# A change to a kernel

A Trainium2 kernel in Tile. Each change is traced through the code before it is run; then its result is given, and at the end why.

## The inputs

From the reference program:

~~~python
D_MODEL = 1024
BATCH = 1
SEQ = 512
DEPTH = 2
CHUNK = 64
N_B_LAYERS = DEPTH // 2
N_A_LAYERS = DEPTH - N_B_LAYERS
SSM_EXPAND = 2
SSM_D_INNER = SSM_EXPAND * D_MODEL
SSM_HEAD_DIM = 64
SSM_HEADS = SSM_D_INNER // SSM_HEAD_DIM
SSM_GROUPS = 8
SSM_HEADS_PER_GROUP = SSM_HEADS // SSM_GROUPS
SSM_STATE = 128
SSM_CONV = 4
SSM_CONV_DIM = SSM_D_INNER + 2 * SSM_GROUPS * SSM_STATE
SSM_IN_DIM = 2 * SSM_D_INNER + 2 * SSM_GROUPS * SSM_STATE + SSM_HEADS
SSD_CHUNK = CHUNK
DT_MIN = 0.001
DT_MAX = 0.1
DIFF_HEAD_DIM = 64
DIFF_V_DIM = 2 * DIFF_HEAD_DIM
DIFF_HEADS = D_MODEL // DIFF_V_DIM
DIFF_WIDTH = DIFF_HEADS * DIFF_V_DIM
KV_DIM = DIFF_HEADS * 2 * DIFF_HEAD_DIM + DIFF_WIDTH
Q_BLOCK = 128
ALIBI_MAX_EXP = 8.0
EPS = 1e-5
kernel_name = "yoco_mamba2_diffattn_alibi_trunk"
_drawn_inputs = setup_inputs
def setup_inputs(seed: int = 0) -> dict:
    key = jax.random.key(seed)
    ks = jax.random.split(key, 18)
    f32 = jnp.float32
    def nrm(k, shape, scale):
        return jax.random.normal(k, shape, f32) * scale
    def gain(k, shape):
        return 1.0 + 0.05 * jax.random.normal(k, shape, f32)
    x = jax.random.normal(ks[0], (BATCH, SEQ, D_MODEL), f32)
    a_norm_g = gain(ks[1], (N_A_LAYERS, D_MODEL))
    a_w_in = nrm(ks[2], (N_A_LAYERS, D_MODEL, SSM_IN_DIM), D_MODEL ** -0.5)
    a_conv_w = nrm(ks[3], (N_A_LAYERS, SSM_CONV, SSM_CONV_DIM), SSM_CONV ** -0.5)
    a_conv_b = nrm(ks[4], (N_A_LAYERS, SSM_CONV_DIM), 0.01)
    u = jax.random.uniform(ks[5], (N_A_LAYERS, SSM_HEADS), f32)
    dt0 = jnp.exp(u * (math.log(DT_MAX) - math.log(DT_MIN)) + math.log(DT_MIN))
    a_dt_bias = dt0 + jnp.log(-jnp.expm1(-dt0))
    a_a_log = jnp.log(jax.random.uniform(ks[6], (N_A_LAYERS, SSM_HEADS), f32, 1.0, 16.0))
    a_d_skip = gain(ks[7], (N_A_LAYERS, SSM_HEADS))
    a_gate_norm_g = gain(ks[8], (N_A_LAYERS, SSM_D_INNER))
    a_w_out = nrm(ks[9], (N_A_LAYERS, SSM_D_INNER, D_MODEL), SSM_D_INNER ** -0.5)
    kv_norm_g = gain(ks[10], (D_MODEL,))
    w_kv = nrm(ks[11], (D_MODEL, KV_DIM), D_MODEL ** -0.5)
    b_norm_g = gain(ks[12], (N_B_LAYERS, D_MODEL))
    b_w_in = nrm(ks[13], (N_B_LAYERS, D_MODEL, 2 * DIFF_WIDTH), D_MODEL ** -0.5)
    b_lambda = nrm(ks[14], (N_B_LAYERS, 4, DIFF_HEAD_DIM), 0.1)
    b_sub_g = gain(ks[15], (N_B_LAYERS, DIFF_V_DIM))
    b_w_out = nrm(ks[16], (N_B_LAYERS, DIFF_WIDTH, D_MODEL), DIFF_WIDTH ** -0.5)
    final_norm_g = gain(ks[17], (D_MODEL,))
    return {"x": x, "a_norm_g": a_norm_g, "a_w_in": a_w_in, "a_conv_w": a_conv_w,
            "a_conv_b": a_conv_b, "a_dt_bias": a_dt_bias, "a_a_log": a_a_log,
            "a_d_skip": a_d_skip, "a_gate_norm_g": a_gate_norm_g, "a_w_out": a_w_out,
            "kv_norm_g": kv_norm_g, "w_kv": w_kv, "b_norm_g": b_norm_g, "b_w_in": b_w_in,
            "b_lambda": b_lambda, "b_sub_g": b_sub_g, "b_w_out": b_w_out,
            "final_norm_g": final_norm_g}
def setup_inputs(seed=0):
    import zlib
    import numpy as np
    out = dict(_drawn_inputs(seed))
    spreads = {}
    factors = {'a_conv_b': 5.005, 'kv_norm_g': 3.068, 'b_norm_g': 3.04, 'b_sub_g': 4.391}
    for name, (base, spread) in spreads.items():
        noise = np.random.default_rng([zlib.crc32(name.encode()), seed]).standard_normal(out[name].shape)
        drawn = base * np.exp(spread * noise) if base else spread * noise
        out[name] = __import__('jax').numpy.asarray(drawn.astype(out[name].dtype))
    for name, factor in factors.items():
        out[name] = (out[name] * factor).astype(out[name].dtype)
    return out
~~~

## The kernel

This version passes the check below.

~~~python
import math
from contextlib import ExitStack
import concourse.bass as bass
import concourse.tile as tile
from concourse import mybir
from concourse.masks import make_identity
from concourse._compat import with_exitstack
F32 = mybir.dt.float32
F32R = mybir.dt.float32r
I32 = mybir.dt.int32
AF = mybir.ActivationFunctionType
ALU = mybir.AluOpType
AX = mybir.AxisListType
PSUM = bass.MemoryType.PSUM
P = 128
S = 512
D = 1024
NT = S // P
KD = D // P
G = 8
R = 4
HD = 64
H = 32
NQ = 4
DH = 8
EPS = 1e-5
LAM0 = 0.8 - 0.6 * math.exp(-0.3)
BIG = 1e30
C_CW, C_CB, C_GA, C_GK, C_GB, C_GG, C_SG, C_DTB, C_AL = 0, 128, 160, 168, 176, 184, 200, 201, 202
N_PAR = 203
class Ordered:
    def __init__(self, tc, engine):
        self.tc, self.engine, self.on = tc, engine, False
    def __getattr__(self, name):
        op = getattr(self.engine, name)
        def call(*args, **kw):
            i = op(*args, **kw)
            if self.on:
                self.tc.keep_in_program_order(i)
            return i
        return call
@with_exitstack
def trunk(ctx, tc, x, x_t, par, w_dt, w_in, w_out, w_kvqg, w_bo, d_skip, lam_qk, fin_g, out):
    nc = tc.nc
    V, A, T = (Ordered(tc, e) for e in (nc.vector, nc.scalar, nc.tensor))
    GP = nc.gpsimd
    const = ctx.enter_context(tc.tile_pool(name="const", bufs=1))
    res = ctx.enter_context(tc.tile_pool(name="res", bufs=1))
    wp = ctx.enter_context(tc.tile_pool(name="wp", bufs=2))
    small = ctx.enter_context(tc.tile_pool(name="small", bufs=2))
    psum = ctx.enter_context(tc.tile_pool(name="psum", bufs=1, space=PSUM))
    def mm_bank(name):
        return psum.tile([P, 512], F32, tag="mm", name=name, bufs=4)
    turns = [0, 1]
    def ss_bank(name):
        turns[0] += 1
        tag = "mm" if turns[0] % turns[1] >= 3 else "ss"
        return psum.tile([P, 512], F32, tag=tag, name=name, bufs=3 if tag == "ss" else 4)
    def long_bank(name):
        return psum.tile([P, 512], F32, tag="long", name=name)
    order_a = "z0 g0 g1 z1 g2 g3 z2 g4 o0 g5 z3 g6 g7 o1 o2".split()
    segs = []
    order_b = "v0 k0 q0 t0 k1 q1 v1 t1 k2 q2 b0 v2 t2 k3 q3 v3 t3 b1 b2 b3".split()
    for it in order_a + ["p6", "p7"] + order_b:
        segs += [(it[0], int(it[1]), k) for k in range(2 if it[0] in "zgo" else 1)]
    prm = const.tile([P, N_PAR], F32, name="prm")
    nc.scalar.dma_start(prm[:], par)
    x_tok = res.tile([P, NT, D], F32, name="x_tok")
    ident = const.tile([P, P], F32, name="ident")
    make_identity(nc, ident)
    sg1 = const.tile([P, 1], F32, name="sg1")
    def source(seg):
        kind, a, b = seg
        if kind == "z":
            return w_in[a * 6 + b], [prm[:, C_GA + 4 * b + i:C_GA + 4 * b + i + 1] for i in range(4)]
        if kind == "g":
            return w_in[(a // 2) * 6 + 2 + (a % 2) * 2 + b], [prm[:, C_GA + 4 * b + i:C_GA + 4 * b + i + 1] for i in range(4)]
        if kind == "o":
            return w_out[a * 2 + b], [prm[:, C_GG + 4 * a + i:C_GG + 4 * a + i + 1] for i in range(4)]
        if kind == "p":
            return w_out[a], [prm[:, C_GG + 2 * a + i // 2:C_GG + 2 * a + i // 2 + 1] for i in range(4)]
        if kind == "v":
            return w_kvqg[4 + a], [prm[:, C_GK + i:C_GK + i + 1] for i in range(8)]
        if kind == "k":
            return w_kvqg[a], [prm[:, C_GK + i:C_GK + i + 1] for i in range(8)]
        if kind == "q":
            return w_kvqg[8 + a], [prm[:, C_GB + i:C_GB + i + 1] for i in range(8)]
        if kind == "t":
            return w_kvqg[12 + a], [prm[:, C_GB + i:C_GB + i + 1] for i in range(8)]
        return w_bo[a], [sg1[:, 0:1] for _ in range(4)]
    ready = {}
    fetched = [0]
    first = []
    def fetch(upto):
        while fetched[0] < min(upto, len(segs)):
            i = fetched[0]
            seg = segs[i]
            fetched[0] += 1
            src, gains = source(seg)
            nk = len(gains)
            w = 2048 // nk
            raw = wp.tile([P, nk, w], F32, tag="raw", name=f"raw{i}", bufs=2)
            hi = wp.tile([P, nk, w], F32R, tag="whi", name=f"whi{i}", bufs=2)
            lo = wp.tile([P, nk, w], F32R, tag="wlo", name=f"wlo{i}", bufs=2)
            def head(k):
                A.activation(hi[:, k, :], raw[:, k, :], AF.Copy, scale=gains[k])
            def rest(k):
                V.scalar_tensor_tensor(out=lo[:, k, :], in0=raw[:, k, :], scalar=gains[k],
                                       in1=hi[:, k, :].bitcast(F32), op0=ALU.mult, op1=ALU.subtract)
            if i == 0:
                for k in range(nk):
                    load_x(k)
                    nc.sync.dma_start(raw[:, k, :], src[:, k * w:(k + 1) * w])
                first.extend((head, rest))
            else:
                nc.sync.dma_start(raw.rearrange("p k n -> p (k n)"), src)
                for k in range(nk):
                    head(k)
                    rest(k)
            ready[seg] = (hi, lo)
    def use(seg):
        fetch(segs.index(seg) + 3)
        return ready.pop(seg)
    def mm3(ps, lhs, rhs, first, last):
        (lh, ll), (rh, rl) = lhs, rhs
        T.matmul(ps, lhsT=lh, rhs=rh, start=first, stop=False)
        T.matmul(ps, lhsT=lh, rhs=rl, start=False, stop=False)
        T.matmul(ps, lhsT=ll, rhs=rh, start=False, stop=last)
    def rsqrt(v, n, tag, bufs=2):
        y = small.tile([P, n], F32, tag=f"{tag}_y", name=f"{tag}_y", bufs=bufs)
        c = small.tile([P, n], F32, tag=f"{tag}_c", name=f"{tag}_c", bufs=bufs)
        iy = small.tile([P, n], I32, tag=f"{tag}_i", name=f"{tag}_i", bufs=bufs)
        V.tensor_scalar(out=iy, in0=v.bitcast(I32), scalar1=1, scalar2=None, op0=ALU.logical_shift_right)
        V.tensor_scalar(out=y.bitcast(I32), in0=iy, scalar1=-1.0, scalar2=float(0x5F3759DF), op0=ALU.mult, op1=ALU.add)
        for _ in range(3):
            V.scalar_tensor_tensor(out=c, in0=y, scalar=-0.5, in1=y, op0=ALU.mult, op1=ALU.mult)
            V.tensor_tensor(out=c, in0=c, in1=v, op=ALU.mult)
            V.scalar_tensor_tensor(out=y, in0=c, scalar=1.5, in1=y, op0=ALU.add, op1=ALU.mult)
        return y
    def rsqrt1(v26, tag, bufs=2):
        y = small.tile([P, 1], F32, tag=f"{tag}_y", name=f"{tag}_y", bufs=bufs)
        c = small.tile([P, 1], F32, tag=f"{tag}_c", name=f"{tag}_c", bufs=bufs)
        iy = small.tile([P, 1], I32, tag=f"{tag}_i", name=f"{tag}_i", bufs=bufs)
        V.tensor_scalar(out=iy, in0=v26.bitcast(I32), scalar1=1, scalar2=None, op0=ALU.logical_shift_right)
        V.tensor_scalar(out=y.bitcast(I32), in0=iy, scalar1=-1.0, scalar2=float(0x5F3759DF - 2 ** 31), op0=ALU.mult, op1=ALU.add)
        for a in (3.0, 12.0, 768.0):
            V.scalar_tensor_tensor(out=c, in0=y, scalar=v26, in1=y, op0=ALU.mult, op1=ALU.mult)
            V.scalar_tensor_tensor(out=y, in0=c, scalar=-a, in1=y, op0=ALU.add, op1=ALU.mult)
        return y
    def run(gen):
        for _ in gen:
            pass
    done = set()
    dense = [None]
    def fill(n):
        for _ in range(n):
            next(dense[0], None)
    def until(key):
        while key not in done:
            next(dense[0])
    def squares(ss, t):
        sq = small.tile([P, D], F32, tag="wide", name=f"sq{t}", bufs=2)
        A.activation(sq, x_tok[:, t, :], AF.Square, accum_out=ss[:, t:t + 1])
    def scales(tag, ss):
        V.tensor_scalar(out=ss, in0=ss, scalar1=1.0 / D, scalar2=EPS, op0=ALU.mult, op1=ALU.add)
        col = res.tile([P, NT], F32, tag="r_col", name=f"{tag}r_col")
        V.tensor_copy(col, rsqrt(ss, NT, "y"))
        w = small.tile([P, NT + 1, P], F32, tag="wide", name=f"{tag}diag", bufs=2)
        GP.memset(w[:, NT], 1.0)
        for t in range(NT):
            GP.tensor_tensor(out=w[:, t], in0=ident, in1=col[:, t:t + 1].to_broadcast([P, P]), op=ALU.mult)
        ps = long_bank(f"{tag}ps_r")
        T.matmul(ps, lhsT=w[:, NT], rhs=w[:, 0:NT].rearrange("p t n -> p (t n)"), start=True, stop=True)
        row = res.tile([P, S], F32, tag="r_row", name=f"{tag}r_row")
        A.copy(row, ps)
        return col, row
    def turn_rows(tag, t, xn, hh, hl):
        for b in range(2):
            ps = ss_bank(f"{tag}tp{t}_{b}")
            for i in range(4):
                k = 4 * b + i
                T.transpose(ps[:, i * P:(i + 1) * P], xn[:, k * P:(k + 1) * P], ident)
            psv = ps.rearrange("p (k n) -> p k n", n=P)
            oh = hh[:, 4 * b:4 * b + 4, t * P:(t + 1) * P]
            A.copy(oh, psv)
            V.tensor_tensor(out=hl[:, 4 * b:4 * b + 4, t * P:(t + 1) * P], in0=psv, in1=oh.bitcast(F32), op=ALU.subtract)
    def new_h(tag):
        return [res.tile([P, KD, S], F32R, tag=f"hT_{i}", name=f"{tag}_{i}") for i in ("hi", "lo")]
    def tok_mm(ps, t, b, w):
        tk = slice(t * P, (t + 1) * P)
        for k in range(4):
            kk = 4 * b + k
            mm3(ps, (hh[:, kk, tk], hl[:, kk, tk]), (w[0][:, k, :], w[1][:, k, :]), b == 0 and k == 0, b == 1 and k == 3)
            yield
    hh, hl = new_h("a")
    sctx = ExitStack()
    sm = sctx.enter_context(tc.tile_pool(name="setup", bufs=1))
    bctx = ExitStack()
    bp = bctx.enter_context(tc.tile_pool(name="bp", bufs=1))
    bp2 = bctx.enter_context(tc.tile_pool(name="bp2", bufs=2))
    zt = {}
    yT = {}
    conv_out = {}
    def z_out(j, t, ps):
        zs = bp2.tile([P, 512], F32, tag="zs", name=f"zs{j}_{t}", bufs=6)
        A.activation(zs, ps, AF.Silu, scale=r_col[:, t:t + 1])
        zt[j, t] = zs
    warm = ss_bank("warm")
    for i in range(24):
        T.transpose(warm[:, 0:P], ident, ident)
    xt = [bp2.tile([P, 2, S], F32, tag="yl", name=f"xt{i}", bufs=4) for i in range(4)]
    def load_x(k):
        nc.sync.dma_start(xt[k // 2][:, k % 2, :], x_t[:, k, :])
    def split_x(k):
        A.copy(hh[:, k, :], xt[k // 2][:, k % 2, :])
        V.tensor_tensor(out=hl[:, k, :], in0=xt[k // 2][:, k % 2, :], in1=hh[:, k, :].bitcast(F32), op=ALU.subtract)
    fetch(1)
    head, rest = first
    wh, wl = ready.pop(("z", 0, 0))
    for k in range(4, KD):
        load_x(k)
    pz0 = [mm_bank(f"pz0_{t}") for t in range(NT)]
    V.on = A.on = True
    for k in range(4):
        split_x(k)
        head(k)
        rest(k)
    V.on = A.on = False
    for k in range(4):
        for t in range(NT):
            tk = slice(t * P, (t + 1) * P)
            mm3(pz0[t], (hh[:, k, tk], hl[:, k, tk]), (wh[:, k, :], wl[:, k, :]), k == 0, False)
    for k in range(4, KD):
        split_x(k)
    fetch(2)
    for t in range(NT):
        nc.sync.dma_start(x_tok[:, t, :], x[t * P:(t + 1) * P, :])
    ss = sm.tile([P, NT], F32, name="ass")
    for t in range(NT):
        squares(ss, t)
    r_col, r_row = scales("a", ss)
    V.tensor_scalar(out=sg1, in0=prm[:, C_SG:C_SG + 1], scalar1=1.0 - LAM0, scalar2=None, op0=ALU.mult)
    dtw_raw = sm.tile([P, KD, H], F32, name="dtw_raw")
    nc.sync.dma_start(dtw_raw[:], w_dt)
    dwh = bp2.tile([P, KD, NQ, H], F32R, tag="yh", name="dwh", bufs=4)
    dwl = bp2.tile([P, KD, NQ, H], F32R, tag="yl", name="dwl", bufs=4)
    for k in range(KD):
        src = dtw_raw[:, k, :].unsqueeze(1).to_broadcast([P, NQ, H])
        gk = prm[:, C_GA + k:C_GA + k + 1]
        A.activation(dwh[:, k], src, AF.Copy, scale=gk)
        V.scalar_tensor_tensor(out=dwl[:, k], in0=src, scalar=gk, in1=dwh[:, k].bitcast(F32), op0=ALU.mult, op1=ALU.subtract)
    ps_dt = ss_bank("ps_dt")
    for k in range(KD):
        mm3(ps_dt, (dwh[:, k].rearrange("p c h -> p (c h)"), dwl[:, k].rearrange("p c h -> p (c h)")),
            (hh[:, k, :], hl[:, k, :]), k == 0, k == KD - 1)
    pre = sm.tile([P, P], F32, name="pre")
    for c in range(NQ):
        sl = slice(c * H, (c + 1) * H)
        V.tensor_tensor(out=pre[sl, :], in0=ps_dt[sl, c * P:(c + 1) * P], in1=r_row[sl, c * P:(c + 1) * P], op=ALU.mult)
    V.tensor_scalar(out=pre, in0=pre, scalar1=prm[:, C_DTB:C_DTB + 1], scalar2=None, op0=ALU.add)
    e1 = sm.tile([P, P], F32, name="e1")
    A.activation(e1, pre, AF.Abs)
    A.activation(e1, e1, AF.Exp, scale=-1.0)
    q1 = sm.tile([P, P], F32, name="q1")
    V.tensor_scalar(out=q1, in0=e1, scalar1=2.0, scalar2=None, op0=ALU.add)
    V.reciprocal(q1, q1)
    V.tensor_tensor(out=q1, in0=q1, in1=e1, op=ALU.mult)
    q2 = sm.tile([P, P], F32, name="q2")
    V.tensor_tensor(out=q2, in0=q1, in1=q1, op=ALU.mult)
    pl = sm.tile([P, P], F32, name="pl")
    V.tensor_scalar(out=pl, in0=q2, scalar1=2.0 / 17.0, scalar2=None, op0=ALU.mult)
    for m in (15, 13, 11, 9, 7, 5, 3):
        V.scalar_tensor_tensor(out=pl, in0=pl, scalar=2.0 / m, in1=q2, op0=ALU.add, op1=ALU.mult)
    V.scalar_tensor_tensor(out=pl, in0=pl, scalar=2.0, in1=q1, op0=ALU.add, op1=ALU.mult)
    dtp = sm.tile([P, P], F32, name="dtp")
    V.scalar_tensor_tensor(out=dtp, in0=pre, scalar=0.0, in1=pl, op0=ALU.max, op1=ALU.add)
    ea = sm.tile([P, 1], F32, name="ea")
    A.activation(ea, prm[:, C_AL:C_AL + 1], AF.Exp)
    adt = sm.tile([P, P], F32, name="adt")
    V.tensor_scalar(out=adt, in0=dtp, scalar1=ea, scalar2=-1.0, op0=ALU.mult, op1=ALU.mult)
    ones = sm.tile([P, P], F32, name="ones")
    GP.memset(ones, 1.0)
    acs = sm.tile([P, P], F32, name="acs")
    V.tensor_tensor_scan(out=acs, data0=ones, data1=adt, initial=0.0, op0=ALU.mult, op1=ALU.add)
    acs_d = tc.dram_tile([H, NQ, P], F32, name="acs_d")
    for c in range(NQ):
        nc.sync.dma_start(acs_d[:, c, :], acs[c * H:(c + 1) * H, :])
    toe = sm.tile([P, P], F32, name="toe")
    A.activation(toe, acs, AF.Exp, scale=-1.0, bias=acs[:, P - 1:P])
    dsk = const.tile([P, H], F32, name="dsk")
    nc.scalar.dma_start(dsk[:], d_skip.partition_broadcast(P))
    w0 = use(("z", 0, 1))
    for t in range(NT):
        run(tok_mm(pz0[t], t, 1, w0))
        z_out(0, t, pz0[t])
    ps_tt = ss_bank("ps_tt")
    for i, src in enumerate((dtp, acs, toe)):
        T.transpose(ps_tt[:, i * P:(i + 1) * P], src, ident)
    tok = const.tile([P, 4, NQ, H], F32, name="tok")
    V.tensor_copy(tok[:, 0:3].rearrange("p a c h -> p (a c h)"), ps_tt[:, 0:3 * P])
    A.activation(tok[:, 3], tok[:, 1], AF.Exp)
    dt_tok, acs_tok, toe_tok, eacs_tok = (tok[:, i] for i in range(4))
    def z_proj(j):
        pz = [mm_bank(f"pz{j}_{t}") for t in range(NT)]
        for b in range(2):
            w = use(("z", j, b))
            for t in range(NT):
                yield from tok_mm(pz[t], t, b, w)
                if b:
                    z_out(j, t, pz[t])
    def conv(ps, ft, name, bufs):
        xc = bp2.tile([P, S], F32, tag=f"xc_{name}", name=f"xc{ft}", bufs=bufs)
        cw = [prm[:, C_CW + 4 * ft + k:C_CW + 4 * ft + k + 1] for k in range(4)]
        u = small.tile([P, S], F32, tag="wide", name=f"u{ft}", bufs=2)
        V.tensor_tensor(out=u, in0=ps, in1=r_row, op=ALU.mult)
        A.activation(xc, u, AF.Identity, scale=cw[3], bias=prm[:, C_CB + ft:C_CB + ft + 1])
        for k in (2, 1, 0):
            d = 3 - k
            V.scalar_tensor_tensor(out=xc[:, d:], in0=u[:, :S - d], scalar=cw[k], in1=xc[:, d:], op0=ALU.mult, op1=ALU.add)
        A.activation(xc, xc, AF.Silu)
        return xc
    def group_proj(g):
        pg = [mm_bank(f"pg{g}_{i}") for i in range(4)]
        fts = [(16 + g, "b", 1), (24 + g, "c", 2), (2 * g, "x0", 1), (2 * g + 1, "x1", 1)]
        outs = []
        for b in range(2):
            wh, wl = use(("g", g, b))
            for i in range(4):
                cs = slice(i * P, (i + 1) * P)
                for k in range(4):
                    kk = 4 * b + k
                    mm3(pg[i], (wh[:, k, cs], wl[:, k, cs]), (hh[:, kk, :], hl[:, kk, :]),
                        b == 0 and k == 0, b == 1 and k == 3)
                    yield
                if b:
                    outs.append(conv(pg[i], *fts[i]))
        conv_out[g] = outs
    def out_mm(po, j, t, w):
        tk = slice(t * P, (t + 1) * P)
        for k in range(4):
            yh, yl = yT[2 * j + k // 2]
            mm3(po, (yh[:, k % 2, tk], yl[:, k % 2, tk]), (w[0][:, k, :], w[1][:, k, :]), k == 0, k == 3)
            yield
    def out_proj(j):
        for n in range(2):
            w = use(("o", j, n))
            ns = slice(n * 512, (n + 1) * 512)
            for t in range(NT):
                po = mm_bank(f"po{j}_{n}_{t}")
                yield from out_mm(po, j, t, w)
                V.tensor_tensor(out=x_tok[:, t, ns], in0=po, in1=x_tok[:, t, ns], op=ALU.add)
    def pair_mm(g, t, w):
        yh, yl = yT[g]
        tk = slice(t * P, (t + 1) * P)
        for n in range(2):
            ns = slice(n * 512, (n + 1) * 512)
            po = mm_bank(f"pp{g}_{n}_{t}")
            for k in range(2):
                mm3(po, (yh[:, k, tk], yl[:, k, tk]), (w[0][:, 2 * k + n, :], w[1][:, 2 * k + n, :]), k == 0, k == 1)
                yield
            V.tensor_tensor(out=x_tok[:, t, ns], in0=po, in1=x_tok[:, t, ns], op=ALU.add)
    def stream_a():
        for it in order_a[1:]:
            j = int(it[1])
            yield from {"z": z_proj, "g": group_proj, "o": out_proj}[it[0]](j)
            done.add(it)
        w = use(("p", 6, 0))
        for t in range(NT):
            yield from pair_mm(6, t, w)
        done.add("p6")
        while True:
            yield
    decs = {}
    def decays(j):
        for g in (2 * j, 2 * j + 1):
            hs = slice(R * g, R * g + R)
            dec = bp.tile([P, R, NQ, P], F32, tag="dec", name=f"dec{g}", bufs=2)
            nc.sync.dma_start(dec.rearrange("p h c l -> p (h c l)"),
                                acs_d[hs].rearrange("h c l -> (h c l)").partition_broadcast(P))
            een = small.tile([P, R, 2], F32, tag="een", name=f"een{g}")
            GP.tensor_copy(een, dec[:, :, 1:3, P - 1])
            for h in range(R):
                GP.tensor_tensor(out=dec[:, h], in0=dec[:, h], in1=acs_tok[:, :, R * g + h].unsqueeze(2).to_broadcast([P, NQ, P]), op=ALU.subtract)
                GP.affine_select(out=dec[:, h], in_=dec[:, h], compare_op=ALU.is_ge, fill=-BIG, base=0,
                                 pattern=[[0, NQ], [1, P]], channel_multiplier=-1)
            decs[g] = (dec, een)
        for g in (2 * j, 2 * j + 1):
            dec, een = decs[g]
            A.activation(een, een, AF.Exp)
            for h in range(0, R, 2):
                A.activation(dec[:, h:h + 2], dec[:, h:h + 2], AF.Exp)
    def ssd(g):
        bc, cc, x0, x1 = conv_out.pop(g)
        xc = (x0, x1)
        dec, een = decs.pop(g)
        hs = slice(R * g, R * g + R)
        pcb = long_bank(f"pcb{g}")
        for c in range(NQ):
            cs = slice(c * P, (c + 1) * P)
            T.matmul(pcb[:, cs], lhsT=bc[:, cs], rhs=cc[:, cs], start=True, stop=True)
        pbt = ss_bank(f"pbt{g}")
        for c in range(3):
            T.transpose(pbt[:, c * P:(c + 1) * P], bc[:, c * P:(c + 1) * P], ident)
        bt = bp.tile([P, 3, P], F32, tag="bt", name=f"bt{g}")
        A.copy(bt.rearrange("p c n -> p (c n)"), pbt[:, 0:3 * P])
        xdt = bp.tile([P, NQ, R, HD], F32, tag="xdt", name=f"xdt{g}")
        dx = bp.tile([P, NQ, R, HD], F32, tag="dx", name=f"dx{g}")
        for j in range(2):
            pxt = ss_bank(f"pxt{g}_{j}")
            for c in range(NQ):
                T.transpose(pxt[:, c * P:(c + 1) * P], xc[j][:, c * P:(c + 1) * P], ident)
            pv = pxt.rearrange("p (c h e) -> p c h e", h=2, e=HD)
            h2 = slice(R * g + 2 * j, R * g + 2 * j + 2)
            V.tensor_tensor(out=xdt[:, :, 2 * j:2 * j + 2, :], in0=pv, in1=dt_tok[:, :, h2].unsqueeze(3).to_broadcast([P, NQ, 2, HD]), op=ALU.mult)
            V.tensor_tensor(out=dx[:, :, 2 * j:2 * j + 2, :], in0=pv,
                            in1=dsk[:, h2].unsqueeze(1).unsqueeze(3).to_broadcast([P, NQ, 2, HD]), op=ALU.mult)
        xe = bp.tile([P, 3, R, HD], F32, tag="xe", name=f"xe{g}")
        for c in range(3):
            GP.tensor_tensor(out=xe[:, c], in0=xdt[:, c], in1=toe_tok[:, c, hs].unsqueeze(2).to_broadcast([P, R, HD]), op=ALU.mult)
        for h in range(R):
            V.tensor_tensor(out=dec[:, h], in0=dec[:, h], in1=pcb.rearrange("p (c l) -> p c l", l=P), op=ALU.mult)
        hst = bp.tile([P, 3, R, HD], F32, tag="hst", name=f"hst{g}")
        hsf = hst.rearrange("p c h e -> p c (h e)")
        psA = ss_bank(f"psA{g}")
        for c in range(2):
            T.matmul(psA[:, c * 256:(c + 1) * 256], lhsT=bt[:, c, :], rhs=xe[:, c].rearrange("p h e -> p (h e)"), start=True, stop=True)
        A.copy(hsf[:, 0], psA[:, 0:256])
        GP.tensor_tensor(out=hst[:, 1], in0=hst[:, 0], in1=een[:, :, 0:1].to_broadcast([P, R, HD]), op=ALU.mult)
        V.tensor_tensor(out=hsf[:, 1], in0=psA[:, 256:512], in1=hsf[:, 1], op=ALU.add)
        psB = ss_bank(f"psB{g}")
        T.matmul(psB[:, 0:256], lhsT=bt[:, 2, :], rhs=xe[:, 2].rearrange("p h e -> p (h e)"), start=True, stop=True)
        GP.tensor_tensor(out=hst[:, 2], in0=hst[:, 1], in1=een[:, :, 1:2].to_broadcast([P, R, HD]), op=ALU.mult)
        V.tensor_tensor(out=hsf[:, 2], in0=psB[:, 0:256], in1=hsf[:, 2], op=ALU.add)
        ss4 = small.tile([P, NQ], F32, tag="ss4", name=f"ss4{g}")
        tmp = bp.tile([P, NQ, R, HD], F32, tag="tmp", name=f"tmp{g}")
        pyd = []
        for q in range(2):
            pyd.append(ss_bank(f"pyd{g}_{q}"))
            for c in (2 * q, 2 * q + 1):
                for h in range(R):
                    o = (c % 2) * 256 + h * HD
                    T.matmul(pyd[q][:, o:o + HD], lhsT=dec[:, h, c, :], rhs=xdt[:, c, h, :], start=True, stop=True)
            dq = dx[:, 2 * q:2 * q + 2].rearrange("p c h e -> p c (h e)")
            V.tensor_tensor(out=dq, in0=pyd[q].rearrange("p (c e) -> p c e", c=2), in1=dq, op=ALU.add)
        if g % 2 and g < G - 1:
            decays((g + 1) // 2)
        po1 = ss_bank(f"po1{g}")
        T.matmul(po1[:, 256:512], lhsT=cc[:, P:2 * P], rhs=hsf[:, 0], start=True, stop=True)
        po2 = ss_bank(f"po2{g}")
        for c in (2, 3):
            T.matmul(po2[:, (c - 2) * 256:(c - 1) * 256], lhsT=cc[:, c * P:(c + 1) * P], rhs=hsf[:, c - 1], start=True, stop=True)
        V.tensor_tensor(out=tmp[:, 1], in0=po1[:, 256:512].rearrange("p (h e) -> p h e", e=HD),
                        in1=eacs_tok[:, 1, hs].unsqueeze(2).to_broadcast([P, R, HD]), op=ALU.mult)
        V.tensor_tensor(out=tmp[:, 2:4], in0=po2.rearrange("p (c h e) -> p c h e", h=R, e=HD),
                        in1=eacs_tok[:, 2:4, hs].unsqueeze(3).to_broadcast([P, 2, R, HD]), op=ALU.mult)
        zo = (g % 2) * 256
        u = dx.rearrange("p c h e -> p c (h e)")
        tm = tmp.rearrange("p c h e -> p c (h e)")
        for c in range(NQ):
            if c:
                GP.tensor_tensor(out=u[:, c], in0=u[:, c], in1=tm[:, c], op=ALU.add)
            V.tensor_tensor(out=u[:, c], in0=u[:, c], in1=zt[g // 2, c][:, zo:zo + 256], op=ALU.mult)
            A.activation(tm[:, c], u[:, c], AF.Square, accum_out=ss4[:, c:c + 1])
        v4 = small.tile([P, NQ], F32, tag="v4", name=f"v4{g}")
        V.tensor_scalar(out=v4, in0=ss4, scalar1=1.0 / 256.0, scalar2=EPS, op0=ALU.mult, op1=ALU.add)
        r4 = rsqrt(v4, NQ, "y")
        for c in range(NQ):
            A.activation(tm[:, c], u[:, c], AF.Copy, scale=r4[:, c:c + 1])
        yh = bp2.tile([P, 2, S], F32R, tag="yh", name=f"yh{g}", bufs=4)
        yl = bp2.tile([P, 2, S], F32R, tag="yl", name=f"yl{g}", bufs=4)
        for j in range(2):
            pyt = ss_bank(f"pyt{g}_{j}")
            for c in range(NQ):
                T.transpose(pyt[:, c * P:(c + 1) * P], tm[:, c, j * P:(j + 1) * P], ident)
            A.copy(yh[:, j, :], pyt)
            V.tensor_tensor(out=yl[:, j, :], in0=pyt, in1=yh[:, j, :].bitcast(F32), op=ALU.subtract)
        yT[g] = (yh, yl)
    decays(0)
    dense[0] = stream_a()
    for g in range(G):
        until(f"g{g}")
        ssd(g)
    until("p6")
    hh, hl = new_h("b")
    done.clear()
    w7 = use(("p", 7, 0))
    ss = small.tile([P, NT], F32, tag="bss", name="bss", bufs=1)
    for t in range(NT):
        run(pair_mm(7, t, w7))
        turn_rows("b", t, x_tok[:, t], hh, hl)
        squares(ss, t)
    r_col, r_row = scales("b", ss)
    bctx.close()
    sctx.close()
    turns[:] = [0, 4]
    cp = ctx.enter_context(tc.tile_pool(name="cp", bufs=1))
    cp2 = ctx.enter_context(tc.tile_pool(name="cp2", bufs=2))
    v_sb = cp.tile([P, NT, D], F32, name="v_sb")
    def v_proj(n):
        wh, wl = use(("v", n, 0))
        cs = slice(n * 256, (n + 1) * 256)
        for t in range(NT):
            pv = mm_bank(f"pv{n}_{t}")
            tk = slice(t * P, (t + 1) * P)
            for k in range(KD):
                mm3(pv[:, 0:256], (hh[:, k, tk], hl[:, k, tk]), (wh[:, k, :], wl[:, k, :]), k == 0, k == KD - 1)
                yield
            A.activation(v_sb[:, t, cs], pv[:, 0:256], AF.Copy, scale=r_col[:, t:t + 1])
    lq = small.tile([P, 4, 64], F32, tag="wide", name="lq", bufs=2)
    nc.scalar.dma_start(lq.rearrange("p a d -> p (a d)"), lam_qk.rearrange("a d -> (a d)").partition_broadcast(P))
    lqv = lq.rearrange("p (a b) d -> p a b d", b=2)
    lp = small.tile([P, 2, 64], F32, name="lp", bufs=1)
    V.tensor_tensor(out=lp, in0=lqv[:, :, 0], in1=lqv[:, :, 1], op=ALU.mult)
    ls = small.tile([P, 2], F32, name="ls", bufs=1)
    V.reduce_sum(ls, lp, axis=AX.X)
    A.activation(ls, ls, AF.Exp)
    nlam = small.tile([P, 1], F32, name="nlam", bufs=1)
    V.scalar_tensor_tensor(out=nlam, in0=ls[:, 1:2], scalar=-LAM0, in1=ls[:, 0:1], op0=ALU.add, op1=ALU.subtract)
    disti = cp2.tile([P, S], I32, tag="og", name="disti", bufs=1)
    GP.iota(disti, pattern=[[-1, S]], base=S - P, channel_multiplier=1)
    dist = cp.tile([P, S], F32, name="dist")
    V.tensor_copy(dist, disti)
    A.activation(dist, dist, AF.Abs)
    GP.memset(dist[0:64, S - 64:S], BIG)
    kT, qT, gT, oT = {}, {}, {}, {}
    def feat_proj(kind, p):
        wh, wl = use((kind, p, 0))
        pf = [mm_bank(f"p{kind}{p}_{i}") for i in range(2)]
        for i in range(2):
            cs = slice(i * P, (i + 1) * P)
            for k in range(KD):
                mm3(pf[i], (wh[:, k, cs], wl[:, k, cs]), (hh[:, k, :], hl[:, k, :]), k == 0, k == KD - 1)
                yield
            h = 2 * p + i
            u = small.tile([P, S], F32, tag="wide", name=f"{kind}u{h}", bufs=2)
            V.tensor_tensor(out=u, in0=pf[i], in1=r_row, op=ALU.mult)
            if kind == "t":
                gt = cp2.tile([P, S], F32, tag="gt", name=f"gt{h}", bufs=4)
                A.activation(gt, u, AF.Silu)
                gT[h] = gt
            else:
                a = cp2.tile([P, S], F32R, tag="far" if kind == "k" else "qh", name=f"{kind}h{h}", bufs=2)
                b = cp2.tile([P, S], F32R, tag="kl" if kind == "k" else "far", name=f"{kind}l{h}", bufs=2)
                A.copy(a, u)
                V.tensor_tensor(out=b, in0=u, in1=a.bitcast(F32), op=ALU.subtract)
                two = cp2.tile([P, 2, S], F32R, tag=f"{kind}2", name=f"{kind}2{h}", bufs=2)
                for m in range(2):
                    own, far = slice(64 * m, 64 * m + 64), slice(64 - 64 * m, 128 - 64 * m)
                    nc.sync.dma_start(two[own, m, :].bitcast(F32), a[own, :].bitcast(F32))
                    nc.sync.dma_start(two[far, m, :].bitcast(F32), (a if kind == "k" else b)[own, :].bitcast(F32))
                (kT if kind == "k" else qT)[h] = (two, a if kind == "q" else b)
    def bo_mm(pb, w, h, t, n):
        oh, ol = oT[h]
        tk = slice(t * P, (t + 1) * P)
        k = h % 2
        mm3(pb, (oh[:, tk], ol[:, tk]), (w[0][:, 2 * k + n, :], w[1][:, 2 * k + n, :]), k == 0 and h < DH - 2, k == 1 and (h < DH - 4 or h == DH - 1))
    def b_out(p):
        w = use(("b", p, 0))
        for t in range(NT):
            for n in range(2):
                ns = slice(n * 512, (n + 1) * 512)
                pb = mm_bank(f"pb{p}_{t}_{n}")
                for k in range(2):
                    bo_mm(pb, w, 2 * p + k, t, n)
                    yield
                V.tensor_tensor(out=x_tok[:, t, ns], in0=pb, in1=x_tok[:, t, ns], op=ALU.add)
    def stream_b():
        for it in order_b:
            p = int(it[1])
            if it == "b2":
                break
            yield from b_out(p) if it[0] == "b" else v_proj(p) if it[0] == "v" else feat_proj(it[0], p)
            done.add(it)
        while True:
            yield
    st = {}
    def scores(h, t):
        if t == 0:
            bias = cp2.tile([P, S], F32, tag="bias", name=f"bias{h}")
            V.tensor_scalar(out=bias, in0=dist, scalar1=-(2.0 ** (2 - h)), scalar2=None, op0=ALU.mult)
            st[h] = (bias, small.tile([P, 2, NT], F32, tag="mx", name=f"mx{h}"),
                     small.tile([P, 2, NT], F32, tag="sums", name=f"sums{h}"), [])
        bias, mx, sums, s = st[h]
        (k2, kl), (q2, qh) = kT[h], qT[h]
        n = (t + 1) * P
        tq = slice(t * P, (t + 1) * P)
        s.append([cp2.tile([P, n], F32, tag=f"s{t}_{i}", name=f"s{h}_{t}_{i}", bufs=1) for i in range(2)])
        for i in range(2):
            ps = ss_bank(f"sc{h}_{t}_{i}")
            r = slice(64 * i, 64 * i + 64)
            T.matmul(ps[:, :n], lhsT=q2[:, i, tq], rhs=k2[:, i, :n], start=True, stop=False)
            T.matmul(ps[:, :n], lhsT=qh[r, tq], rhs=kl[r, :n], start=False, stop=True)
            so = s[t][i]
            V.tensor_tensor_reduce(out=so, in0=ps[:, :n], in1=bias[:, S - n:], scale=-0.125, scalar=3e38,
                                   op0=ALU.add, op1=ALU.min, accum_out=mx[:, i, t:t + 1])
            A.activation(so, so, AF.Exp, scale=-1.0, bias=mx[:, i, t:t + 1], accum_out=sums[:, i, t:t + 1])
    def ratios(h):
        sums = st[h][2]
        c = small.tile([P, NT], F32, tag="ratio", name=f"ratio{h}")
        V.reciprocal(c, sums[:, 1])
        V.scalar_tensor_tensor(out=c, in0=c, scalar=nlam, in1=sums[:, 0], op0=ALU.mult, op1=ALU.mult)
        st[h] += (c, long_bank(f"po{h}"), [], cp2.tile([P, NT, P], F32, tag="on", name=f"on{h}"),
                  small.tile([P, NT], F32, tag="o_ss", name=f"o_ss{h}"))
    def turn(h, t):
        s, c, wT = st[h][3], st[h][4], st[h][6]
        n = (t + 1) * P
        w = s[t][0]
        V.scalar_tensor_tensor(out=w, in0=s[t][1], scalar=c[:, t:t + 1], in1=w, op0=ALU.mult, op1=ALU.add)
        pt = ss_bank(f"pt{h}_{t}")
        for b in range(t + 1):
            T.transpose(pt[:, b * P:(b + 1) * P], w[:, b * P:(b + 1) * P], ident)
        wT.append(cp2.tile([P, S], F32, tag="wT", name=f"wT{h}_{t}"))
        A.copy(wT[t][:, :n], pt[:, :n])
    def values(h, t):
        po, wT, on, ss = st[h][5:9]
        for b in range(t + 1):
            T.matmul(po[:, t * P:(t + 1) * P], lhsT=wT[t][:, b * P:(b + 1) * P], rhs=v_sb[:, b, h * P:(h + 1) * P], start=b == 0, stop=b == t)
        A.copy(on[:, t], po[:, t * P:(t + 1) * P])
        sq = cp2.tile([P, P], F32, tag="sq", name=f"sq{h}_{t}")
        A.activation(sq, on[:, t], AF.Square, accum_out=ss[:, t:t + 1])
    def norm_head(h):
        sums = st[h][2]
        po, wT, on, ss = st[h][5:9]
        v = small.tile([P, NT], F32, tag="o_v", name=f"o_v{h}")
        V.scalar_tensor_tensor(out=v, in0=sums[:, 0], scalar=EPS * P, in1=sums[:, 0], op0=ALU.mult, op1=ALU.mult)
        V.tensor_tensor(out=v, in0=v, in1=ss, op=ALU.add)
        V.tensor_scalar(out=v, in0=v, scalar1=1.0 / P, scalar2=None, op0=ALU.mult)
        r = rsqrt(v, NT, "o")
        V.tensor_tensor(out=on, in0=on, in1=r.unsqueeze(2).to_broadcast([P, NT, P]), op=ALU.mult)
    def gate_head(h):
        on = st.pop(h)[7]
        until(f"t{h // 2}")
        pt = ss_bank(f"pot{h}")
        for t in range(NT):
            T.transpose(pt[:, t * P:(t + 1) * P], on[:, t, :], ident)
        og = cp2.tile([P, S], F32, tag="og", name=f"og{h}", bufs=1)
        V.tensor_tensor(out=og, in0=pt, in1=gT.pop(h), op=ALU.mult)
        oh = cp2.tile([P, S], F32R, tag="oh", name=f"oh{h}", bufs=4)
        ol = cp2.tile([P, S], F32R, tag="ol", name=f"ol{h}", bufs=4)
        A.copy(oh, og)
        V.tensor_tensor(out=ol, in0=og, in1=oh.bitcast(F32), op=ALU.subtract)
        oT[h] = (oh, ol)
    dense[0] = stream_b()
    for h in range(DH):
        until(f"q{h // 2}")
        if h > 0:
            until(f"v{(h - 1) // 2}")
            ratios(h - 1)
        for t in range(NT):
            if h > 0:
                turn(h - 1, t)
                fill(1)
            scores(h, t)
            fill(1)
            if h > 0:
                values(h - 1, t)
                fill(1)
            if t == 0 and h > 1:
                gate_head(h - 2)
        if h > 0:
            norm_head(h - 1)
    until("b1")
    turns[:] = [0, 1]
    w2, w3 = use(("b", 2, 0)), use(("b", 3, 0))
    fg = res.tile([P, D], F32, tag="hT_lo", name="fg")
    nc.sync.dma_start(fg[:], fin_g.partition_broadcast(P))
    pb = []
    def start(i):
        t, n = i // 2, i % 2
        pb.append((long_bank if i == 4 else mm_bank if i < 4 else ss_bank)(f"pb3_{t}_{n}"))
        for h in (4, 5):
            bo_mm(pb[i], w2, h, t, n)
    def more(i, h):
        bo_mm(pb[i], w3, h, i // 2, i % 2)
    ss = small.tile([P, NT, 2], F32, tag="f_ss", name="fss", bufs=1)
    ot = [cp2.tile([P, D], F32, tag="k2" if t < 2 else "q2", name=f"ot{t}", bufs=2) for t in range(NT)]
    def end(i):
        t, n = i // 2, i % 2
        more(i, 7)
        hs = slice(n * 512, (n + 1) * 512)
        y = x_tok[:, t, hs]
        V.tensor_tensor(out=y, in0=pb[i], in1=y, op=ALU.add)
        A.activation(pb[i], y, AF.Square, accum_out=ss[:, t, n:n + 1])
        GP.tensor_tensor(out=ot[t][:, hs], in0=y, in1=fg[:, hs], op=ALU.mult)
        if n == 0:
            return
        v = small.tile([P, 1], F32, tag="f_v", name=f"f_v{t}", bufs=2)
        V.tensor_tensor(out=v, in0=ss[:, t, 0:1], in1=ss[:, t, 1:2], op=ALU.add)
        V.tensor_scalar(out=v, in0=v, scalar1=2.0 ** 26 / D, scalar2=EPS * 2.0 ** 26, op0=ALU.mult, op1=ALU.add)
        r = rsqrt1(v, "f")
        for n in range(2):
            hs = slice(n * 512, (n + 1) * 512)
            o = ot[t][:, hs]
            if t == NT - 1 and n == 0:
                V.tensor_scalar(out=o, in0=o, scalar1=r, scalar2=None, op0=ALU.mult)
            else:
                A.activation(o, o, AF.Copy, scale=r)
            nc.sync.dma_start(out[t * P:(t + 1) * P, hs], o)
    ratios(DH - 1)
    T.on = True
    turn(DH - 1, 0)
    start(0)
    turn(DH - 1, 1)
    values(DH - 1, 0)
    turn(DH - 1, 2)
    start(1)
    values(DH - 1, 1)
    turn(DH - 1, 3)
    start(2)
    values(DH - 1, 2)
    gate_head(6)
    values(DH - 1, 3)
    norm_head(DH - 1)
    start(3)
    more(0, 6)
    more(1, 6)
    more(2, 6)
    more(3, 6)
    start(4)
    more(4, 6)
    start(5)
    more(5, 6)
    gate_head(7)
    start(6)
    end(0)
    end(1)
    end(2)
    end(3)
    end(4)
    end(5)
    start(7)
    more(6, 6)
    more(7, 6)
    end(6)
    end(7)
def kernel(x, a_norm_g, a_w_in, a_conv_w, a_conv_b, a_dt_bias, a_a_log, a_d_skip, a_gate_norm_g,
           a_w_out, kv_norm_g, w_kv, b_norm_g, b_w_in, b_lambda, b_sub_g, b_w_out, final_norm_g):
    import numpy as np
    import concourse.bacc as bacc
    from concourse.bass_utils import run_bass_kernel_spmd
    def rows(v):
        return np.asarray(v).reshape(-1, P).T
    def blocks(w, kt=4, cols=512):
        w = np.asarray(w)
        k, n = w.shape
        return w.reshape(k // (kt * P), kt, P, n // cols, cols).transpose(3, 0, 2, 1, 4).reshape(-1, P, kt * cols)
    def pairs(w):
        return w.reshape(-1, 2, P, 1024).transpose(0, 2, 1, 3).reshape(-1, P, 2048)
    wo = np.asarray(a_w_out)[0]
    w = np.asarray(a_w_in)[0]
    zw, xw, bw, cw, dw = np.split(w, [2048, 4096, 5120, 6144], axis=1)
    parts = []
    for j in range(4):
        parts.append(zw[:, 512 * j:512 * j + 512])
        for g in (2 * j, 2 * j + 1):
            parts += [bw[:, P * g:P * g + P], cw[:, P * g:P * g + P], xw[:, 256 * g:256 * g + 256]]
    conv = np.asarray(a_conv_w)[0].reshape(4, 32, P).transpose(2, 1, 0).reshape(P, 128)
    par = np.concatenate([
        conv, rows(np.asarray(a_conv_b)[0]), rows(np.asarray(a_norm_g)[0]), rows(kv_norm_g), rows(np.asarray(b_norm_g)[0]),
        rows(np.asarray(a_gate_norm_g)[0]), rows(np.asarray(b_sub_g)[0]),
        np.tile(np.asarray(a_dt_bias)[0], 4)[:, None], np.tile(np.asarray(a_a_log)[0], 4)[:, None],
    ], axis=1)
    arrays = {
        "x": np.asarray(x)[0],
        "x_t": np.asarray(x)[0].T.reshape(KD, P, S).transpose(1, 0, 2),
        "par": par,
        "w_dt": dw.reshape(KD, P, H).transpose(1, 0, 2),
        "w_in": blocks(np.concatenate(parts, axis=1)),
        "w_out": np.concatenate([blocks(wo[512 * j:512 * j + 512]) for j in range(3)] + [pairs(wo[1536:])]),
        "w_kvqg": np.concatenate([blocks(w_kv, 8, 256), blocks(np.asarray(b_w_in)[0], 8, 256)]),
        "w_bo": pairs(np.asarray(b_w_out)[0]),
        "d_skip": np.asarray(a_d_skip)[0],
        "lam_qk": np.asarray(b_lambda)[0],
        "fin_g": np.asarray(final_norm_g),
    }
    arrays = {f"in_{k}": np.ascontiguousarray(v) for k, v in arrays.items()}
    nc = bacc.Bacc("TRN2", target_bir_lowering=False, num_devices=1)
    args = [nc.dram_tensor(k, v.shape, mybir.dt.from_np(v.dtype), kind="ExternalInput").ap() for k, v in arrays.items()]
    o = nc.dram_tensor("out", (S, D), F32, kind="ExternalOutput").ap()
    with tile.TileContext(nc, schedule_with_timeline_sim=True) as tc:
        trunk(tc, *args, o)
    r = run_bass_kernel_spmd(nc, [arrays], core_ids=[0])
    return r.results[0]["out"].reshape(1, S, D)
~~~

## The check

Each version is built for the chip and then run in the instruction-level simulator with its race detector on. The run must end, and the outputs must be finite and agree with the reference within bounds. A version can fail by a data race, a semaphore race, a deadlock, NaN or inf, wrong values, a read of memory that it has not written, or a refusal by the build. The simulator fills memory that was never written with NaN and refuses most reads of bytes that still belong to an earlier tile. Tile gives a tile its slot at its first write; tiles of one tag take their slots in the order in which the code first writes them, while other ready work may be reordered; a deadlock over slots is found when the kernel is built.

## Change 1, to the kernel above

~~~diff
--- before.py
+++ after.py
@@ -539,16 +539,20 @@
                 A.activation(gt, u, AF.Silu)
                 gT[h] = gt
             else:
-                a = cp2.tile([P, S], F32R, tag="far" if kind == "k" else "qh", name=f"{kind}h{h}", bufs=2)
-                b = cp2.tile([P, S], F32R, tag="kl" if kind == "k" else "far", name=f"{kind}l{h}", bufs=2)
+                a = cp2.tile([P, S], F32R, tag="far_h", name=f"{kind}h{h}", bufs=1)
+                b = cp2.tile([P, S], F32R, tag="far_l", name=f"{kind}l{h}", bufs=1)
                 A.copy(a, u)
                 V.tensor_tensor(out=b, in0=u, in1=a.bitcast(F32), op=ALU.subtract)
-                two = cp2.tile([P, 2, S], F32R, tag=f"{kind}2", name=f"{kind}2{h}", bufs=2)
-                for m in range(2):
-                    own, far = slice(64 * m, 64 * m + 64), slice(64 - 64 * m, 128 - 64 * m)
-                    nc.sync.dma_start(two[own, m, :].bitcast(F32), a[own, :].bitcast(F32))
-                    nc.sync.dma_start(two[far, m, :].bitcast(F32), (a if kind == "k" else b)[own, :].bitcast(F32))
-                (kT if kind == "k" else qT)[h] = (two, a if kind == "q" else b)
+                parts = [(a, b, "q2")] if kind == "q" else [(a, a, "kh2"), (b, b, "kl2")]
+                made = []
+                for near, off, tag in parts:
+                    two = cp2.tile([P, 2, S], F32R, tag=tag, name=f"{tag}_{h}", bufs=2)
+                    for m in range(2):
+                        own, far = slice(64 * m, 64 * m + 64), slice(64 - 64 * m, 128 - 64 * m)
+                        nc.sync.dma_start(two[own, m, :].bitcast(F32), near[own, :].bitcast(F32))
+                        nc.sync.dma_start(two[far, m, :].bitcast(F32), off[own, :].bitcast(F32))
+                    made.append(two)
+                (kT if kind == "k" else qT)[h] = made
     def bo_mm(pb, w, h, t, n):
         oh, ol = oT[h]
         tk = slice(t * P, (t + 1) * P)
@@ -581,15 +585,14 @@
             st[h] = (bias, small.tile([P, 2, NT], F32, tag="mx", name=f"mx{h}"),
                      small.tile([P, 2, NT], F32, tag="sums", name=f"sums{h}"), [])
         bias, mx, sums, s = st[h]
-        (k2, kl), (q2, qh) = kT[h], qT[h]
+        (kh2, kl2), (q2,) = kT[h], qT[h]
         n = (t + 1) * P
         tq = slice(t * P, (t + 1) * P)
         s.append([cp2.tile([P, n], F32, tag=f"s{t}_{i}", name=f"s{h}_{t}_{i}", bufs=1) for i in range(2)])
         for i in range(2):
             ps = ss_bank(f"sc{h}_{t}_{i}")
-            r = slice(64 * i, 64 * i + 64)
-            T.matmul(ps[:, :n], lhsT=q2[:, i, tq], rhs=k2[:, i, :n], start=True, stop=False)
-            T.matmul(ps[:, :n], lhsT=qh[r, tq], rhs=kl[r, :n], start=False, stop=True)
+            T.matmul(ps[:, :n], lhsT=q2[:, i, tq], rhs=kh2[:, i, :n], start=True, stop=False)
+            T.matmul(ps[:, :n], lhsT=q2[:, i, tq], rhs=kl2[:, i, :n], start=False, stop=True)
             so = s[t][i]
             V.tensor_tensor_reduce(out=so, in0=ps[:, :n], in1=bias[:, S - n:], scale=-0.125, scalar=3e38,
                                    op0=ALU.add, op1=ALU.min, accum_out=mx[:, i, t:t + 1])
@@ -673,7 +676,7 @@
     def more(i, h):
         bo_mm(pb[i], w3, h, i // 2, i % 2)
     ss = small.tile([P, NT, 2], F32, tag="f_ss", name="fss", bufs=1)
-    ot = [cp2.tile([P, D], F32, tag="k2" if t < 2 else "q2", name=f"ot{t}", bufs=2) for t in range(NT)]
+    ot = [cp2.tile([P, D], F32, tag="kh2" if t < 2 else "q2", name=f"ot{t}", bufs=2) for t in range(NT)]
     def end(i):
         t, n = i // 2, i % 2
         more(i, 7)
~~~

### Trace

1. The diff, hunk by hunk.
   - `feat_proj`, k and q branch: `a` moves from tag "far" or "qh" (bufs 2) to "far_h" (bufs 1). `b` moves from "kl" or "far" (bufs 2) to "far_l" (bufs 1).
   - Same branch: tag "k2" goes. "kh2" and "kl2" arrive, two slots each of `[P, 2, S]`; "q2" stays at two. `kT[h]` becomes `[kh2, kl2]` and `qT[h]` becomes `[q2]`.
   - `scores`: the unpacking changes. The second matmul contracts 128 rows of `q2` with `kl2` instead of 64 rows of `qh` with `kl`.
   - Tail: `ot[0]` and `ot[1]` use tag "kh2" instead of "k2".
   - No PSUM bank, shape of `ps`, or hand-written semaphore changes.

2. Space. A `[P, S]` F32R tile is 2048 bytes per partition and a `[P, 2, S]` tile is 4096. Before: far 4096, qh 4096, kl 4096, k2 8192, q2 8192, total 28672. After: far_h 2048, far_l 2048, kh2 8192, kl2 8192, q2 8192, total 28672. The pool `cp2` does not grow. `ot` is `[P, D]` F32, 4096 bytes, so "kh2" keeps its slot size.

3. Which bytes reach each half of the new tiles? For m=0, `own` is 0:64 and `far` is 64:128; for m=1 they swap.
   - kind "q": `(a, b, "q2")` writes q2[0:64, 0] from a[0:64] and q2[64:128, 0] from b[0:64]. For m=1, q2[64:128, 1] comes from a[64:128] and q2[0:64, 1] from b[64:128]. So q2 holds the high part on its own rows and the low part on the far rows.
   - kind "k": `(a, a, "kh2")` puts the high part of half m on both row ranges, and `(b, b, "kl2")` does the same with the low part.
   - All 128 partitions and both values of m are written in each tile, four DMAs per tile, so the wider read in `scores` meets no unwritten row.

4. The product. For i=0, the first matmul gives qh·kh + ql·kh over features 0:64. The second gives qh·kl + ql·kl over the same features, where before it gave only qh·kl. The sum is now (qh+ql)·(kh+kl), the complete product. The extra ql·kl term is tiny and moves the result toward the reference. For i=1, the rows 64:128 carry qh against kl and rows 0:64 carry ql against kl, both for features 64:128. No other half leaks in, because `off[own, :]` selects the same features as `near[own, :]`.

5. Operand legality. `q2[:, i, tq]` is `[128, 128]` and `kl2[:, i, :n]` is `[128, n]`, n from 128 to 512. Both start at partition 0 and both are F32R in SBUF. The output is at most 512 fp32 columns, one bank. Does writing `kl2` by DMA instead of by an engine break the rounded format? `b` is an F32R tile written by `V.tensor_tensor`, and the DMA copies it with both sides bitcast to F32, so no cast takes place and the bits stay. A DMA on the sync queue may not cast, as the Trainium skill's page "DMA: Bandwidth & Descriptors" says, and this one does not. The partition step is in dim 0 of each access pattern, on both sides.

6. Accumulation flags. `start=True` on the first matmul and `start=False, stop=True` on the second go to the same columns and partitions of one `ss_bank` tile. All M=128 output partitions are written by both, so the second adds where the first set the bits. The following `V.tensor_tensor_reduce` reads the bank after the second matmul, by the dependency on `ps`.

7. Slot order for "far_h" and "far_l" with one buffer. The first writes come in the order k heads 0, 1, q heads 0, 1, k heads 2, 3, q heads 2, 3, and so on. For k head 0, `a` is written by `A.copy(a, u)`, read by `V.tensor_tensor` and by four DMAs into kh2; `b` is read by four DMAs into kl2. After that nothing keeps either: `scores` no longer names `a` or `b`. For q head 0, two DMAs read `a` and two read `b`. The copy for k head 1 therefore waits only on transfers that precede it in the code. Could a DMA still be reading when the slot is rewritten? The DMAs are tracked readers of the tile, so the release waits for their completion.

8. Can those DMAs wait on something that comes later? The DMA into kh2 for head 2 needs the slot of head 0, whose last reader is `scores(0, 3)`. Stream trips: `until("q0")` at h=0 ends one yield into t0. Head 0 adds 4 fills and head 1 adds 12, giving 17 `next` calls into t0's 16 yields and then k1.
   The exact count matters: the 17th call finishes t0 and reaches k1's first yield, which follows only the first `mm3` of head 2. No copy or DMA of head 2 has been coded yet. At h=2, `until("q1")` codes the rest of k1 and q1, after all of `scores(0, …)` and `scores(1, …)`.

9. Middle trip. h=4 begins with `until("q2")`. Heads 2 and 3 are already scored in the code, so kh2, kl2 and q2 for heads 4 and 5 wait on `scores(2, 3)` and `scores(3, 3)`, both earlier. Could k2's projection be coded too soon through the fills? At h=3, `until("v1")` ends at the first yield of t1 and 12 fills reach yield 13 of 16, so k2 is untouched.
   Last trip: h=5 runs `until("v2")`, leaving one yield of t2, then 12 fills give 13. `until("q3")` at h=6 codes k3 and q3 after `scores(5, 3)`. Every slot wait in the three pair tags points backwards.

10. Is there a cycle through shared tags? While `a` of head 3 waits for head 2's DMAs, it can hold a "wide" tile `u`. Head 2's DMAs wait for `scores(0, 3)`, which needs an ss or mm bank, `bias` and `s3_i`. Its bank is first written earlier in the same tag order than `pf` of k1, because `scores(0, …)` precedes k1's code, and "wide" is not used by `scores`. The weights on the sync queue for later segments do not gate `scores(0, …)` either. Every edge traced in this step runs from later code to earlier code, so no loop forms among them. A single buffer can cost time here.

11. Tail. `ot[0]` and `ot[1]` take kh2 slots last held by heads 6 and 7. Their first writes are the `GP.tensor_tensor` of `end(0)` and `end(2)`, after `scores(7, 3)`. `ot[2]` and `ot[3]` take q2 slots under the same condition. No "k2" tag is left in use; names `k2`, `qh` and `kl` are no longer read anywhere.

12. Python shapes. `(kh2, kl2), (q2,) = kT[h], qT[h]` unpacks a two-element list and a one-element list, which is what `made` holds for each kind. The loop variable `tag` and the list `parts` stay local to `feat_proj`. Tile names such as `kl2_0` differ from the low tile of head 2, named `kl2`, and each tile gives an explicit tag, so that name does not join the "kl2" tag.

13. Weighing. The product is complete and correctly paired, space is unchanged, and all new reads are covered by four DMAs per tile. The riskiest new access is the single-buffered `a`, held until DMAs that may wait for a kh2 slot. It closes on `until(f"q{h // 2}")`, which places each new pair of heads after the scores that free its slots, and on the removal of `qh` and `kl` from `scores`. No fault was found, so the forecast is that the version passes.

Verdict before the run: it passes the check (chance of passing: 91 in 100).

### Result

The version passed the check. It also gave the right result on a Trainium2 chip.

## Why change 1 passed

A near version was refused by the build:

~~~text
ValueError: Not enough space for pool "cp2" with 81 kb per partition, max_allocated=0 in MemoryType.SB. There was 78.59375 kb per partition left
  Pool allocated at kernel.py:497
  line 784, in kernel: trunk(tc, *args, o)
~~~

From that version to this one:

~~~diff
--- before.py
+++ after.py
@@ -540,6 +540,6 @@
                 gT[h] = gt
             else:
-                a = cp2.tile([P, S], F32R, tag="far_h", name=f"{kind}h{h}", bufs=2)
-                b = cp2.tile([P, S], F32R, tag="far_l", name=f"{kind}l{h}", bufs=2)
+                a = cp2.tile([P, S], F32R, tag="far_h", name=f"{kind}h{h}", bufs=1)
+                b = cp2.tile([P, S], F32R, tag="far_l", name=f"{kind}l{h}", bufs=1)
                 A.copy(a, u)
                 V.tensor_tensor(out=b, in0=u, in1=a.bitcast(F32), op=ALU.subtract)
~~~

The tightest place is the space of `cp2`. From the code, `feat_proj` now needs two slots of 4096 bytes for each of "kh2", "kl2" and "q2", plus `far_h` and `far_l`. With `bufs=1` those two take 4096 bytes. Adding gt 8 KiB, bias 4, the s tiles 10, on 4, wT 4, sq 1, og 2, oh 8 and ol 8 gives exactly 77 KiB. The near version's `bufs=2` adds 4096 bytes, which is the message's 81 kb against 78.59375 kb left. The deciding rule, from the message and the code, is that all `bufs` slots of every tag must fit in what remains.

One buffer is enough because `scores` no longer reads `qh` or `kl`: after the subtract, only the copies into `two` read `a` and `b`. Those copies may wait for a pair slot, but `until(f"q{h // 2}")` places each new pair of heads after the scores that free the slots.

The product holds because `q2` carries high rows beside low rows, while `kh2` and `kl2` repeat one part on both halves. The two full-height matmuls therefore sum (qh+ql)·(kh+kl).

The trace in hindsight. The forecast was right. Step 2 decides the near version's matter: 28672 bytes before and after, so the pool does not grow; it did not add up the whole pool, which comes to 77 KiB and leaves 1.59375 KiB. Steps 7 to 9 justify the single buffers, and their counts hold: 1+4+12 is 17 calls, past t0's 16 yields, and 13 of 16 in t1 and in t2. The pass settles the doubts of steps 7 to 10 about slot cycles. The chip run also settles step 5's doubt about values copied by DMA through F32 bitcasts, for this kernel.

To carry over. When a change splits tiles into new tags in a nearly full pool, add up `bufs` times bytes over every tag. Before cutting a tag to one buffer, check that the readers of the old tile, here the subtract and the copies, need only slots that earlier code frees.
